# A change to a kernel

A Trainium2 kernel in raw Bass. Each change is traced through the code before it is run; then its result is given, and at the end why.

## The inputs

From the reference program:

~~~python
D_MODEL = 1024
BATCH = 1
SEQ = 1024
DEPTH = 1
H_R = 8
N_R = 64
C_R = H_R * N_R
DECAY_LORA = 64
AAA_LORA = 64
GATE_LORA = 128
RW_SIZES = (C_R, C_R, C_R, DECAY_LORA, AAA_LORA, GATE_LORA)
RW_COLS = sum(RW_SIZES)
LNX_EPS = 64e-5
H_M = 4
DK_M = 64
DV_M = 128
C_MQK = H_M * DK_M
C_MV = H_M * DV_M
ML_SIZES = (C_MQK, C_MQK, C_MV, C_MV, H_M, H_M)
ML_COLS = sum(ML_SIZES)
QK_CONV = 4
CHUNK = 64
GATE_CAP = 15.0
N_IN = RW_COLS + ML_COLS
D_MIX = C_R + C_MV
D_FF = 2816
FFN_CONV = 3
NORM_EPS = 1e-6
_first_inputs = first_inputs
_narrow_inputs = first_inputs
D_RNN = 1024
RNN_BLOCKS = 8
RNN_BLOCK_W = D_RNN // RNN_BLOCKS
CONV_W = 4
LRU_C = 8.0
N_HEADS = 8
QK_NOPE = 128
QK_ROPE = 64
QK_DIM = QK_NOPE + QK_ROPE
V_DIM = 128
Q_LORA = 256
KV_LORA = 256
ROPE_THETA = 10000.0
Q_BLOCK = 128
N_GROUPS = 8
EXPERTS_PER_GROUP = 8
N_EXPERTS = N_GROUPS * EXPERTS_PER_GROUP
TOP_K = 2
D_EXPERT = 256
MOE_BLOCK = 128
EPS = 1e-6
_drawn_inputs = setup_inputs
def setup_inputs(seed=0):
    out = dict(first_inputs(seed))
    for name, value in second_inputs(seed + 1).items():
        if name != "x":
            out[name + "_2"] = value
    return out
def setup_inputs(seed=0):
    import zlib
    import numpy as np
    out = dict(_drawn_inputs(seed))
    spreads = {}
    factors = {'conv_b_2': 7.234,
     'lru_ba_2': 64.0,
     'lru_bx_2': 64.0,
     'q_norm_g_2': 8.0,
     'kv_norm_g_2': 8.0,
     'qk_norm_q_g_2': 8.0,
     'qk_norm_k_g_2': 8.0,
     'router_bg_2': 64.0,
     'router_be_2': 64.0,
     'lru_wa_2': 4.461,
     'norm2_g_2': 4.715}
    for name, (base, spread) in spreads.items():
        noise = np.random.default_rng([zlib.crc32(name.encode()), seed]).standard_normal(out[name].shape)
        drawn = base * np.exp(spread * noise) if base else spread * noise
        out[name] = __import__('jax').numpy.asarray(drawn.astype(out[name].dtype))
    for name, factor in factors.items():
        out[name] = (out[name] * factor).astype(out[name].dtype)
    return out
~~~

## The kernel

This version passes the check below. Parts that the changes do not touch are left out, as marked.

~~~python
import math
from contextlib import ExitStack
import numpy as np
import concourse.bass as bass
from concourse import mybir
F32 = mybir.dt.float32
F32R = mybir.dt.float32r
I32 = mybir.dt.int32
U32 = mybir.dt.uint32
ALU = mybir.AluOpType
ACT = mybir.ActivationFunctionType
AX = mybir.AxisListType
P = 128
SEQ = 1024
HALF = 512
DM = 1024
DT = DM // P
ALIGN = 128
# ... lines 19 to 24 left out
    def sem(name):
        held.append(nc.alloc_semaphore(f"{prefix}_{name}"))
        return held[-1]
# ... lines 28 to 35 left out
def split_matmuls(pe, out, w_hi, w_lo, x_hi, x_lo, first, last, reopened=False):
# ... lines 37 to 39 left out
def keep_clock(pe, out, C, n, width=HALF):
# ... lines 41 to 48 left out
    at, table = 0, {}
# ... lines 50 to 54 left out
        table[name] = at
# ... lines 56 to 59 left out
    at, table = 0, {}
# ... lines 61 to 63 left out
        table[name] = at
        at += n
    return table, at
CONST, NCONST = _const_table()
# ... lines 68 to 104 left out
def lay_out(a):
# ... lines 106 to 108 left out
    L = {k: np.asarray(x)[0] for k, x in a.items() if k not in ("x", "norm_f_g", "positions_2")}
# ... lines 110 to 126 left out
    gates = np.concatenate([w_in[:, 3328:3332], z(28), w_in[:, 3332:3336], z(92)], 1)
# ... lines 128 to 139 left out
    router = np.concatenate([L["router_wg_2"], L["router_we_2"][:, turned_over]], 1)
    router = np.transpose(np.reshape(router, (8, P, 72)), (1, 0, 2)).reshape(P, 8 * 72)
    w13 = np.concatenate([L["exp_w1_2"], L["exp_w3_2"]], 2)
    w13 = np.ascontiguousarray(np.transpose(np.reshape(w13, (8, 8, 8, P, 512))[:, ::-1], (1, 0, 3, 2, 4))).reshape(64 * P, 4096)
    ew2 = np.ascontiguousarray(np.transpose(np.reshape(L["exp_w2_2"], (8, 8, 2, P, DM))[:, ::-1], (1, 0, 3, 2, 4))).reshape(64 * P, 2048)
# ... lines 145 to 157 left out
        self.eng, self.sem, self.n = eng, sem, 0
# ... lines 159 to 167 left out
def mlstm_stage(nc, proj, rows_src, dec_src, y_out, V, C):
# ... lines 169 to 174 left out
    with ExitStack() as ctx:
        sb = lambda n, s, d=F32: ctx.enter_context(nc.sbuf_tensor(f"ml_{n}", s, d, align_bytes=phase(s)))
        sem = stage_semaphores(nc, ctx, "ml")
# ... lines 178 to 188 left out
        den, den2, den_sq, v_sum, rms, inv = (sb(n, [P, DT]) for n in ("den", "den2", "den_sq", "v_sum", "rms", "inv"))
# ... lines 190 to 206 left out
        stored = [sem(f"stored{i}") for i in range(2)]
# ... lines 208 to 488 left out
CH = 64
NCH = SEQ // CH
def rwkv_scan_stage(nc, scr, masks, cat, first_w, early, have, V, C):
    NB, NL = SEQ // P, LEVELS - 1
    BUFS = 3
    BANK_T, BANK_X, BANK_Z, BANK_Y, BANK_S, BANK_M = 0, 2, 4, 5, 6, 7
    with ExitStack() as ctx:
        sb = lambda n, s, d=F32: ctx.enter_context(nc.sbuf_tensor(f"rs_{n}", s, d, align_bytes=phase(s)))
        sem = stage_semaphores(nc, ctx, "rs")
# ... lines 498 to 500 left out
        scale = sb("scale", [P, 4, NCH])
# ... lines 502 to 512 left out
        sq, rms, inv = (sb(n, [P, 4, 2, CH]) for n in ("sq", "rms", "inv"))
# ... lines 514 to 516 left out
        ahead = [(first_w[j], have["w_raw"][:, j, :], have["w_hi"][:, j, :], have["w_lo"][:, j, :]) for j in range(2)]
        ahead += [(cat[4 + k], c_raw[:, k, :], early[:, 0, k, :], early[:, 1, k, :]) for k in range(4)]
        ahead_loaded, ahead_hi, ahead_lo = [sem(f"ahead_loaded{i}") for i in range(len(ahead))], sem("ahead_hi"), sem("ahead_lo")
        ps = ctx.enter_context(nc.psum_tensor("rs_ps", [P, 8, 512], F32))
        loaded = [sem(f"loaded{i}") for i in range(BUFS)]
        kv_loaded = [sem(f"kv_loaded{i}") for i in range(BUFS)]
        stored = [sem("stored")]
# ... lines 524 to 540 left out
        half = lambda b, f: ps[:, b, f * 256:(f + 1) * 256].rearrange("p (m t) -> p m t", m=4)
# ... lines 542 to 914 left out
        def _(pool):
# ... lines 916 to 946 left out
            last = (NB - 1) % BUFS
# ... lines 948 to 961 left out
GROUPS = 3
SLOTS = 2 * GROUPS
# ... lines 964 to 969 left out
PAIRS = N_EXP // 2 + EXTRA + OVER_PAIRS
# ... lines 971 to 973 left out
def norm_dense_stage(nc, name, src, w, order, gain, eps_col, V, C, params, out, make_side, inner=None):
    KT, NH = DT, 2
    NT = len(order)
    vecs, consts, vecs_in, consts_in = params
    ones, ident = C[:, CONST["ones"]:CONST["ones"] + P], C[:, CONST["ident"]:CONST["ident"] + P]
    with ExitStack() as ctx:
        sb = lambda n, s, d=F32: ctx.enter_context(nc.sbuf_tensor(f"{name}_{n}", s, d, align_bytes=phase(s)))
        sem = stage_semaphores(nc, ctx, name)
# ... lines 982 to 997 left out
        rms, inv = sb("rms", [P, DT]), sb("inv", [P, DT])
# ... lines 999 to 1003 left out
        stored = [sem(f"stored{i}") for i in range(2)]
# ... lines 1005 to 1017 left out
        kept = [i for i in range(NT) if side.target(i) is None]
# ... lines 1019 to 1222 left out
def feed_stage(nc, cat, xT, w_out, w_up, w_down, x1, x2, gated, next_w, early, kept, V, C):
    KF, CHUNKS, READY, HK = 22, 3, 2, DT // 2
    K_ORDER = [4, 5, 6, 7, 0, 1, 2, 3]
    NP, RING = 7, 6
# ... lines 1227 to 1238 left out
    with ExitStack() as ctx:
        sb = lambda n, s, d=F32: ctx.enter_context(nc.sbuf_tensor(f"ff_{n}", s, d, align_bytes=phase(s)))
        sem = stage_semaphores(nc, ctx, "ff")
# ... lines 1242 to 1254 left out
        rms, inv = sb("rms", [P, DT]), sb("inv", [P, DT])
# ... lines 1256 to 1308 left out
        w_loaded, up_loaded, aux_loaded, x_loaded, stored, x1_stored, g_stored = (
            [sem(f"{n}{i}") for i in range(2)] for n in ("w_loaded", "up_loaded", "aux_loaded", "x_loaded", "stored", "x1_stored", "g_stored"))
# ... lines 1311 to 1328 left out
        def source(q):
            i, s = divmod(q, NP)
            ra, rb = up_raw[i % 2][:, 0, :], up_raw[i % 2][:, 1, :]
            of = sums_of if i else first_sums
# ... lines 1333 to 1951 left out
        def _(pool):
# ... lines 1953 to 1955 left out
            def combine(i, j):
                half = NP * (i - 1)
                ra, rb = up_raw[i % 2][:, 0, :], up_raw[i % 2][:, 1, :]
                of = sums_of if i else first_sums
# ... lines 1960 to 2063 left out
class RwkvSide(Side):
    def __init__(self, nc, lora, w_up_g, scr, proj, ml_rows, ml_dec, V, C, sb, sem, aux, ring, sq, sq_sum, acc_free):
        self.nc, self.lora, self.w_up_g, self.scr, self.V, self.C, self.aux, self.acc_free = nc, lora, w_up_g, scr, V, C, aux, acc_free
        self.proj, self.ml_rows, self.ml_dec = proj, ml_rows, ml_dec
        self.lora_w, self.upg_w = sb("lora_w", [P, 512]), sb("upg_w", [P, 512])
        self.pre, self.mine = sb("pre", [P, SEQ + 3]), sb("mine", [P, SEQ])
        self.wa, self.gl, self.kx, self.a_, self.g, self.reset = (sb(n, [P, SEQ]) for n in ("wa", "gl", "kx", "a", "g", "reset"))
# ... lines 2071 to 2092 left out
        self.v_stored, self.g_stored, self.kt_stored, self.last_stored = (sem(n) for n in ("v_stored", "g_stored", "kt_stored", "last_stored"))
# ... lines 2094 to 2112 left out
        self.o_buf, self.kept, self.stored = o_buf, kept, stored
# ... lines 2114 to 2136 left out
    def tensor(self, pe, i):
        nc, aux = self.nc, self.aux
        ones = self.C[:, CONST["head_ones"]:CONST["head_ones"] + P]
        half = lambda h: slice(h * HALF, (h + 1) * HALF)
# ... lines 2141 to 2248 left out
        nc, V = self.nc, self.V
# ... lines 2250 to 2303 left out
        nc, st, V, aux, acc_free = self.nc, self.st, self.V, self.aux, self.acc_free
# ... lines 2305 to 2414 left out
def second_projection_stage(nc, src, w, order, eps_col, V, C, out, inner_rows, have, lru_w, hg, positions, trig, kpe_at):
    KT, NT, NU, NS, CW = DT, len(order), (len(order) - 1) // 2, 3, 3 * P
# ... lines 2417 to 2427 left out
    with ExitStack() as ctx:
        sb = lambda n, s, d=F32: ctx.enter_context(nc.sbuf_tensor(f"in2_{n}", s, d, align_bytes=phase(s)))
        sem = stage_semaphores(nc, ctx, "in2")
# ... lines 2431 to 2441 left out
        rms, inv, inv_f, inv_sq, mean_2 = (sb(n, [P, DT]) for n in ("rms", "inv", "inv_f", "inv_sq", "mean_2"))
# ... lines 2443 to 2455 left out
        sp_, m8, m16, p8 = sb("sp", [P, 4, DT]), sb("m8", [P, DT]), sb("m16", [P, DT]), sb("p8", [P, DT])
# ... lines 2457 to 2460 left out
        stored, hg_stored, gate_w_loaded = ([sem(f"{n}{i}") for i in range(2)] for n in ("stored", "hg_stored", "gate_w"))
# ... lines 2462 to 2469 left out
        s_ready, q_hi, q_lo, used, p1_kept, taken, tile_done, last_ready, last_done = (
# ... lines 2471 to 3066 left out
def latent_attention_stage(nc, proj, latents, w_q, w_kv, trig, out, first_w, hg, ahead, places, V, C):
# ... lines 3068 to 3074 left out
    with ExitStack() as ctx:
        sb = lambda n, s, d=F32: ctx.enter_context(nc.sbuf_tensor(f"at_{n}", s, d, align_bytes=phase(s)))
        over = lambda n, place, s, d=F32: nc.alloc_sbuf_tensor_at(f"at_{n}", s, d, offset=place)
        sem = stage_semaphores(nc, ctx, "at")
# ... lines 3079 to 3116 left out
        stored = [sem(f"stored{i}") for i in range(2)]
# ... lines 3118 to 3328 left out
        def _(act):
# ... lines 3330 to 3336 left out
            def high_latent(k):
                act.wait_ge(x_loaded[k], 16)
                nc.scalar.activation(x_hi[:, k, :], x_raw[:, k, :], ACT.Copy, scale=V[:, gains[k]:gains[k] + 1]).then_inc(x_hi_done, 1)
            def square_latent(k):
                nc.scalar.activation(x_sq[:, k, :], x_raw[:, k, :], ACT.Square).then_inc(x_squared, 1)
            def take_query(g, f):
# ... lines 3343 to 3348 left out
                nc.scalar.activation(q_g[:, g % 2, fs(f)], q_bank(g, f), ACT.Copy, scale=col("qg_n")).then_inc(q_evicted, 1)
            def take_key(g, f):
# ... lines 3351 to 3356 left out
                nc.scalar.activation(k_g[:, g % 2, fs(f)], k_bank(g, f), ACT.Copy, scale=col("kg_n")).then_inc(k_evicted, 1)
# ... lines 3358 to 3365 left out
            def evict_values(j):
                i, t = divmod(j, NQ)
                act.wait_ge(v_made, j + 1)
                nc.scalar.activation(v_tok[:, 4 * i:4 * i + 4, t * P:(t + 1) * P], v_bank(j).rearrange("p (h d) -> p h d", h=4), ACT.Copy,
                                     scale=kv_inv[:, t:t + 1]).then_inc(v_copied, 1)
# ... lines 3371 to 3375 left out
            def rates(g):
                act.wait_ge(logs_ready, 2 * g + 2)
                nc.scalar.activation(k_sq[:, :], k_sq[:, :], ACT.Exp, scale=-0.5).then_inc(roots_ready, 1)
                if g:
                    act.wait_ge(scales_ready, g)
                nc.scalar.activation(q_inv[:, :], q_root[:, :], ACT.Exp, scale=-0.5).then_inc(roots_ready, 1)
            def probs(h, b):
# ... lines 3383 to 3387 left out
                nc.scalar.activation(pr[:, u, 0:w], score[:, u, 0:w], ACT.Exp, bias=bias[:, n:n + 1],
                                     scale=q_scale[:, h % 2, b:b + 1], accum_out=total[:, n:n + 1]).then_inc(prob_ready, 1)
# ... lines 3390 to 3416 left out
            nc.scalar.activation(kv_rms[:, :], ob[:, 0:NQ], ACT.Sqrt, bias=eps, scale=1.0 / LAT).then_inc(kv_rms_ready, 1)
# ... lines 3418 to 3462 left out
        def _(pe):
            last = [lambda: None]
# ... lines 3465 to 3494 left out
            def value(j):
                i, t = divmod(j, NQ)
                if i == 0:
                    if j >= 2:
                        pe.wait_ge(v_copied, j - 1)
                    if j == NQ - 1:
                        last[0] = lambda: pe.wait_ge(v_copied, NQ)
# ... lines 3502 to 3639 left out
                if b == 7 and g + 1 < H:
                    key(g + 1, 1)
                if (h, b, 1) in late_v:
                    value(late_v[h, b, 1])
            transposes(*every[-1])
            values(*every[-2])
            values(*every[-1])
def merge_stage(nc, hg, att, x2, f_rows, proj, w, br_a, router, router_b, w13, ew2, ahead, wide, at, kept, wa, wb, wa_loaded, wb_loaded, xb, gathered, u_tok, table,
                tok_id, y_id, gates, rms, blk_expert, ids_kept, V, C):
    NT, KT, READY = 3 * DT, DT, 2
    with ExitStack() as ctx:
        sb = lambda n, s, d=F32: ctx.enter_context(nc.sbuf_tensor(f"mr_{n}", s, d, align_bytes=phase(s)))
        sem = stage_semaphores(nc, ctx, "mr")
        tiles = lambda t: t[:, :].rearrange("p (k c) -> p k c", c=SEQ)
        w_raw, w_front, _, a_hi = ahead
        a_lo, b_hi, b_lo = (nc.alloc_sbuf_tensor_at(f"mr_{n}", [P, KT, SEQ], F32R, offset=at[n]) for n in ("a_lo", "b_hi", "b_lo"))
        x = tiles(wide["b_hi"])
# ... lines 3657 to 3675 left out
        def scratch(*shape):
            n = math.prod(shape)
            flat = wide["w"][:, used[0]:used[0] + n]
            used[0] += n
            return flat if len(shape) == 1 else flat.rearrange({2: "p (a b) -> p a b", 3: "p (a b c) -> p a b c"}[len(shape)],
                                                              **dict(zip("bc" if len(shape) == 3 else "b", shape[1:])))
# ... lines 3682 to 3719 left out
        stored = [sem(f"stored{i}") for i in range(2)]
# ... lines 3721 to 3723 left out
                             "acc_ready", "acc_free", "sig_ready"))
        rows_loaded, h0_ready = sem("rows_loaded"), sem("h0_ready")
        r_loaded, bias_loaded, wg_ready, sq_ready, sum_ready, ss_ready, rms_ready, rstd_ready, steps = (
            sem(n) for n in ("r_loaded", "bias_loaded", "wg_ready", "sq_ready", "sum_ready", "ss_ready", "rms_ready", "rstd_ready", "steps"))
        lp_ready, lgs_ready, lt_ready, tr_ready, tr_read, key_ready, exp_done = (
            sem(n) for n in ("lp_ready", "lgs_ready", "lt_ready", "tr_ready", "tr_read", "key_ready", "exp_done"))
        sum_w_ready, count_ready = sem("sum_w_ready"), sem("count_ready")
        hot_ready, rank_ready, bcol_ready, brow_ready, onehot_ready, slots_ready, ids_ready = (
            sem(n) for n in ("hot_ready", "rank_ready", "bcol_ready", "brow_ready", "onehot_ready", "slots_ready", "ids_ready"))
        ident = C[:, CONST["ident"]:CONST["ident"] + P]
        ones = C[:, CONST["ones"]:CONST["ones"] + P]
        iota = C[:, CONST["iota128"]:CONST["iota128"] + P]
        block = ctx.enter_context(nc.Block(no_gpsimd_drain=True))
        @block.sync
        def _(sp):
# ... lines 3739 to 3742 left out
            def weights(e, first):
                if first:
                    sp.dma_start(wa[e], w13[e * P:(e + 1) * P, :]).then_inc(wa_loaded[e], 16)
                else:
                    sp.dma_start(wb[e], ew2[e * P:(e + 1) * P, :]).then_inc(wb_loaded[e], 16)
            for k in range(READY, KT):
                if k >= 4:
                    sp.wait_ge(x_split, k - 3)
                sp.dma_start(raw[k % 4], hg[k]).then_inc(x_loaded[k % 4], 16)
            load(2)
            sp.wait_ge(x_split, KT)
            for k in range(KT):
                if k >= 2:
                    sp.wait_ge(b_split, k - 1)
                sp.dma_start(raw[k % 2], att[k]).then_inc(b_loaded[k % 2], 16)
# ... lines 3758 to 3771 left out
        def _(act):
# ... lines 3773 to 3775 left out
                    act.wait_ge(acc_ready, 2 * (j - 2))
                nc.scalar.copy(w_hi[j % 3], w_raw[:, j % 2, :]).then_inc(w_hi_done, 1)
            def gate(i):
                act.wait_ge(aux_loaded[i % 2], 16 * (i // 2 + 1))
                nc.scalar.activation(aux[:, i % 2, :], aux[:, i % 2, :], ACT.Sigmoid).then_inc(sig_ready, 1)
            act.dma_start(wg[:, :], router).then_inc(r_loaded, 16)
            act.dma_start(br[:, :], router_b.partition_broadcast(P)).then_inc(bias_loaded, 16)
            act.dma_start(rows_f[:, :], f_rows).then_inc(rows_loaded, 16)
            nc.scalar.copy(sum_w[:, 0, :], ones).then_inc(sum_w_ready, 1)
            nc.scalar.copy(sum_w[:, 1, :], C[:, CONST["before"]:CONST["before"] + P]).then_inc(sum_w_ready, 1)
            for k in range(READY, KT):
                act.wait_ge(x_loaded[k % 4], 16 * ((k - READY) // 4 + 1))
# ... lines 3788 to 3811 left out
            nc.scalar.activation(rms[:, :], ss[:, 0:DT], ACT.Sqrt,
                                 bias=C[:, CONST["eps6"]:CONST["eps6"] + 1], scale=1.0 / DM).then_inc(rms_ready, 1)
# ... lines 3814 to 3816 left out
            for t in range(DT):
                u = t % 2
                act.wait_ge(tr_ready, t + 1)
                nc.scalar.activation(ut[t], tr[:, 2 * u:2 * u + 2, :].rearrange("p a b -> p (a b)"), ACT.Copy,
                                     scale=rstd[:, t:t + 1]).then_inc(tr_read, 1)
                act.wait_ge(tr_read, t + 1)
                act.dma_start(u_tok[t * P:(t + 1) * P, :], ut[t]).then_inc(ut_stored[t], 16)
# ... lines 3824 to 3828 left out
            act.dma_start(table[:, 0:2, :], ids[:, N_EXP // 2 - 4:N_EXP // 2 - 2, :]).then_inc(ids_kept, 16)
            act.dma_start(table[:, 2:2 + OVER_PAIRS, :], ids[:, OVER_AT:, :]).then_inc(ids_kept, 16)
            act.dma_start(table[:, 2 + OVER_PAIRS:, :], ids[:, 0:4, :]).then_inc(ids_kept, 16)
        @block.tensor
        def _(pe):
# ... lines 3834 to 3890 left out
            pe.wait_ge(sum_w_ready, 2)
# ... lines 3892 to 3894 left out
            mm.then_inc(count_ready, 1)
# ... lines 3896 to 3913 left out
        def _(dve):
# ... lines 3915 to 3974 left out
            nc.vector.reciprocal(rstd[:, :], rms[:, :]).then_inc(rstd_ready, 1)
# ... lines 3976 to 3978 left out
            for b in range(2):
                half = slice(4 * b, 4 * b + 4)
# ... lines 3981 to 3995 left out
            dve.sem_inc(key_ready, 1)
# ... lines 3997 to 4009 left out
            dve.sem_inc(hot_ready, 1)
            st.link(tt(rat[:, :], m2[:, :], m1[:, :], ALU.subtract))
            dve.sem_inc(key_ready, 1)
# ... lines 4013 to 4021 left out
            dve.wait_ge(count_ready, 1)
# ... lines 4023 to 4082 left out
            dve.sem_inc(ids_ready, 1)
# ... lines 4084 to 4086 left out
            dve.sem_inc(ids_ready, 1)
# ... lines 4088 to 4107 left out
        def _(pool):
# ... lines 4109 to 4111 left out
            def load_br(n):
                pool.wait_ge(stored[n % 2], 16 * (n // 2 + 1))
                pool.dma_start(raw[n % 2], br_a[n]).then_inc(br_loaded[n % 2], 16)
            load_aux(0)
            load_aux(1)
            for i in range(DT):
                pool.wait_ge(acc_free, 2 * i + 2)
                pool.dma_start(br_a[i], o_buf[:, i % 2, :]).then_inc(stored[i % 2], 16)
# ... lines 4120 to 4127 left out
                    pool.wait_ge(m_ready, n + 1)
                    load_br(n + 2)
            for n in range(DT):
                pool.wait_ge(acc_free, 2 * (2 * DT + n) + 2)
                if n + 2 < DT:
                    load_aux(2 * DT + n + 2)
            pool.wait_ge(ids_ready, 1)
            for t in range(DT):
                pool.wait_ge(ut_stored[t], 16)
# ... lines 4137 to 4143 stand in the diff
    with ExitStack() as ctx:
        sb = lambda n, s, d=F32: ctx.enter_context(nc.sbuf_tensor(f"ex_{n}", s, d, align_bytes=phase(s)))
# ... lines 4146 to 4151 stand in the diff
        assert next_place(nc) <= kept_from - 512
        rows_at = lambda t: kept[:, KEPT[t], :]
        xp = ctx.enter_context(nc.psum_tensor("ex_xp", [P, 2, 512], F32))
        ap_ = ctx.enter_context(nc.psum_tensor("ex_ap", [P, 512], F32))
        hp = ctx.enter_context(nc.psum_tensor("ex_hp", [P, 512], F32))
        yp = ctx.enter_context(nc.psum_tensor("ex_yp", [P, 2, 512], F32))
        stored = [sem(f"stored{i}") for i in range(2)]
        i_loaded = [sem(f"i_loaded{i}") for i in range(2)]
        y_got = [[sem(f"y{j}_got{t}") for t in range(DT)] for j in range(2)]
        xp_ready, xT_ready, ap_ready, s1_ready, h_ready, hp_ready, hT_ready, yp_ready, y_low, y_high, wait_held = (
            sem(n) for n in ("xp_ready", "xT_ready", "ap_ready", "s1_ready", "h_ready", "hp_ready", "hT_ready", "yp_ready",
                             "y_low", "y_high", "wait_held"))
# ... lines 4164 to 4169 stand in the diff
        pair_at = dict(zip(plain, list(range(GROUPS)) + list(range(GROUPS + EXTRA, NP_))))
        pair_at.update({t: GROUPS + i for i, t in enumerate(DOUBLES)})
        passes = [(pair, t) for t in range(TAIL) for pair in [pair_at[t]] + [NP_ + i for i, d in enumerate(DOUBLES) if d == t]]
        NS = len(passes)
        last_of = {t: s for s, (_, t) in enumerate(passes)}
        coming = [pair for pair, _ in passes] + [TAIL, TAIL + 1]
# ... lines 4176 to 4178 left out
        BEFORE = {last_of[TAIL + q - GROUPS]: q for q in range(2)}
        LAST_GROUPS = ((TAIL + 2) % GROUPS, LOOP_GROUPS[0])
        wa_free, wb_free = ([sem(f"{n}_free{q}") for q in range(2)] for n in ("wa", "wb"))
        def rest(eng, body):
            n = eng.value_load(blk_expert[0:1, P:P + 1], min_val=1, max_val=MORE)
            with eng.Fori(0, n) as i:
# ... lines 4185 to 4190 stand in the diff
        def _(sp):
            def load(a_free, b_free, a_before, b_before, g, at):
                e = [sp.value_load(blk_expert[0:1, bass.ds(at + u, 1)], min_val=0, max_val=N_EXP - 1) for u in range(2)]
                for u in range(2):
# ... lines 4195 to 4197 left out
                    sp.dma_start(wa[s], w13[bass.ds(e[u] * P, P), :]).then_inc(wa_loaded[s], 16)
                for u in range(2):
# ... lines 4200 to 4202 left out
                    sp.dma_start(wb[s], ew2[bass.ds(e[u] * P, P), :]).then_inc(wb_loaded[s], 16)
            for p in range(2):
                sp.wait_ge(gathered[p], 16)
            for s in range(4, SLOTS):
                sp.dma_start(wa[s], w13[s * P:(s + 1) * P, :]).then_inc(wa_loaded[s], 16)
            for s in range(4, SLOTS):
                sp.dma_start(wb[s], ew2[s * P:(s + 1) * P, :]).then_inc(wb_loaded[s], 16)
            for t in range(GROUPS, TAIL):
                gone = last_of[t - GROUPS] + 1
                load(ap_ready, yp_ready, gone, gone, t % GROUPS, 2 * pair_at[t])
            n = rest(sp, lambda p, i, q: load(wa_free[q], wb_free[q], i + 1, i + 1, LOOP_GROUPS[q], 4 * i + 2 * (TAIL + q)))
            gone = last_of[TAIL + 2 - GROUPS] + 1
            load(ap_ready, yp_ready, gone, gone, LAST_GROUPS[0], 2 * NP_ - 4 + 2 * OVER_PAIRS)
# ... lines 4216 to 4223 stand in the diff
            sp.wait_ge(o_stored, 16 * DT)
        @block.gpsimd
        def _(pool):
            def gather(rows, q):
                pool.indirect_dma_start(xb[:, q, :], None, u_tok, bass.IndirectOffsetOnAxis(rows, 0), bounds_check=SEQ - 1,
                                        oob_is_err=False).then_inc(gathered[q], 16)
            def scatter(rows, q):
                pool.indirect_dma_start(y_tok, bass.IndirectOffsetOnAxis(rows, 0), yb[:, q, :], None, bounds_check=2 * SEQ - 1,
                                        oob_is_err=False).then_inc(stored[q], 16)
            def body(p, i, q):
                half = i + NS // 2
                pool.wait_ge(gathered[q], 16 * half + 16)
                pool.wait_ge(stored[q], 16 * half)
                pool.sem_inc(wait_held, 1)
                nc.gpsimd.tensor_copy(y_row[:, q:q + 1], idx[:, q, 1:2]).then_inc(row_kept, 1)
                pool.wait_ge(row_kept, 2 * (p - NS) + 1)
                pool.sem_inc(wait_held, 1)
                pool.wait_ge(i_loaded[q], 16 * i + 16)
                pool.sem_inc(wait_held, 1)
                nc.gpsimd.tensor_copy(idx[:, q, :], coming_idx[:, q, :]).then_inc(row_kept, 1)
                pool.wait_ge(row_kept, 2 * (p - NS) + 2)
                pool.sem_inc(wait_held, 1)
                pool.dma_start(coming_idx[:, q, :], table[:, bass.ds(2 * i + (q + 4), 1), :].rearrange("p a o -> p (a o)")).then_inc(i_loaded[q], 16)
                pool.wait_ge(xp_ready, p + 1)
                pool.sem_inc(wait_held, 1)
                gather(idx[:, q, 0:1].bitcast(U32), q)
                pool.wait_ge(y_low, p + 1)
                pool.wait_ge(y_high, p + 1)
                pool.sem_inc(wait_held, 1)
                scatter(y_row[:, q:q + 1].bitcast(U32), q)
            def note_rows(at, pair, q):
                nc.gpsimd.tensor_copy(at[:, q, 0:1], tok_id[:, pair:pair + 1]).then_inc(rows_in, 1)
                nc.gpsimd.tensor_copy(at[:, q, 1:2], y_id[:, pair:pair + 1]).then_inc(rows_in, 1)
            for s in range(NS):
# ... lines 4258 to 4260 left out
                if s == GROUPS:
                    for u in range(2):
                        note_rows(idx, TAIL + u, u)
                        note_rows(last_idx, TAIL + 2 + u, u)
                    pool.wait_ge(rows_in, 8)
                    pool.wait_ge(ids_kept, 48)
                    n = pool.value_load(blk_expert[0:1, P:P + 1], min_val=1, max_val=MORE)
                    pool.dma_start(table[:, bass.ds(2 * n, 2), :], last_idx[:, :, :]).then_inc(last_kept, 16)
# ... lines 4269 to 4284 stand in the diff
                pe.wait_ge(gathered[q], 16 * half + 16)
                if not fresh:
                    pe.wait_ge(xT_ready, p)
                for k in range(DT):
                    mm = pe.transpose(xp[:, k // 4, (k % 4) * P:(k % 4 + 1) * P], xb[:, q, k * P:(k + 1) * P], ident)
                mm.then_inc(xp_ready, 1)
            def body(p, half, q, g, uses, fresh=False, frees=None, last=False):
                pe.wait_ge(xT_ready, p + 1)
                for u in range(2):
                    pe.wait_ge(wa_loaded[2 * g + u], 16 * uses + 16)
                if not fresh:
                    pe.wait_ge(h_ready, p)
                for k in range(DT):
                    for u in range(2):
                        mm = pe.matmul(ap_[u * BS:(u + 1) * BS, :], xT[:, k * P + u * BS:k * P + (u + 1) * BS],
                                       wa[2 * g + u][:, k * 512:(k + 1) * 512], start=k == 0, stop=k == DT - 1)
                mm.then_inc(ap_ready, 1)
                if frees is not None:
                    pe.wait_ge(ap_ready, p + 1)
                    pe.sem_inc(wa_free[frees], 1)
                if not last:
                    turn(p + 1, half + q, 1 - q)
                pe.wait_ge(h_ready, p + 1)
                if not fresh:
                    pe.wait_ge(hT_ready, p)
                for k in range(2):
                    mm = pe.transpose(hp[:, k * P:(k + 1) * P], h[:, k * P:(k + 1) * P], ident)
                mm.then_inc(hp_ready, 1)
                pe.wait_ge(hT_ready, p + 1)
                for u in range(2):
                    pe.wait_ge(wb_loaded[2 * g + u], 16 * uses + 16)
                if not fresh:
                    pe.wait_ge(y_low, p)
                    pe.wait_ge(y_high, p)
                for n in range(2):
                    for k in range(2):
                        for u in range(2):
                            mm = pe.matmul(yp[u * BS:(u + 1) * BS, n, :], hT[:, k * P + u * BS:k * P + (u + 1) * BS],
                                           wb[2 * g + u][:, k * DM + n * 512:k * DM + (n + 1) * 512], start=k == 0, stop=k == 1)
                mm.then_inc(yp_ready, 1)
                if frees is not None:
                    pe.wait_ge(yp_ready, p + 1)
                    pe.sem_inc(wb_free[frees], 1)
            turn(0, 0, 0, True)
            for s, (_, t) in enumerate(passes):
                body(s, s // 2, s % 2, t % GROUPS, t // GROUPS, s == 0, BEFORE.get(s))
            n = rest(pe, lambda p, i, q: body(p, i + NS // 2, q, LOOP_GROUPS[q], i + LOOP_USES[q], False, q))
            body(2 * n + NS, n + NS // 2, 0, LAST_GROUPS[0], (TAIL + 2) // GROUPS)
# ... lines 4333 to 4339 stand in the diff
                nc.scalar.activation(s1[:, :], ap_[:, 0:FE], ACT.Silu).then_inc(s1_ready, 1)
                act.wait_ge(hp_ready, p + 1)
# ... lines 4342 to 4356 stand in the diff
        @block.vector
        def _(dve):
            gain = V[:, VEC["norm2_2"]:VEC["norm2_2"] + DT].unsqueeze(2).to_broadcast([P, DT, P])
            def x_copy(p, fresh=False):
                dve.wait_ge(xp_ready, p + 1)
                if not fresh:
                    dve.wait_ge(ap_ready, p)
                nc.vector.tensor_tensor(xT[:, :].rearrange("p (k c) -> p k c", k=DT), xp[:, :, :].rearrange("p a (k c) -> p (a k) c", c=P), gain,
                                        ALU.mult).then_inc(xT_ready, 1)
            def first_row(t):
                dve.wait_ge(y_got[0][t], 16)
                dve.wait_ge(scaled, t + 1)
                nc.vector.scalar_tensor_tensor(out=y_at(0, t), in0=y_at(0, t), scalar=gates[:, 0, t:t + 1], in1=rows_at(t),
                                               op0=ALU.mult, op1=ALU.add).then_inc(acc_ready, 1)
            def body(p, half, q, fresh=False, last=False):
                dve.wait_ge(s1_ready, p + 1)
# ... lines 4373 to 4405 stand in the diff
    ml_rows, ml_dec = scratch("ml_rows", 5, 4, SEQ), scratch("ml_dec", 4, 4)
    cat = scratch("cat", 8, P, SEQ)
    scr = {n: scratch(n, *s) for n, s in (("ar", (4, P, 2 * SEQ)), ("bt", (4, P, SEQ)), ("kt", (4, P, SEQ)), ("v", (4, P, SEQ)),
                                          ("bonus", (4, P, SEQ)), ("g", (4, P, SEQ)), ("scale", (4, P, NCH)))}
    x1, x2 = (scratch(n, DT, P, SEQ) for n in ("x1", "x2"))
    f_rows, gated = scratch("f_rows", P, SEQ), scratch("gated", 22, P, SEQ)
    proj2 = scratch("proj2", 37, P, SEQ)
# ... lines 4413 to 4418 stand in the diff
        gates = ctx.enter_context(nc.sbuf_tensor("gates", [P, 2, DT], F32))
        C = ctx.enter_context(nc.sbuf_tensor("consts_sb", [P, NCONST], F32, align_bytes=ALIGN))
        vecs_in, consts_in = (ctx.enter_context(nc.semaphore(n)) for n in ("vecs_in", "consts_in"))
        eps = CONST["eps6"]
        norm_dense_stage(nc, "in1", a["xT"], a["w_in"], RwkvSide.ORDER, VEC["norm1"], eps, V, C, (a["vecs"], a["consts"], vecs_in, consts_in), proj,
# ... lines 4424 to 4441 left out
        wide, at = {}, {}
        def widen(n, w):
            at[n] = next_place(nc)
            wide[n] = ctx.enter_context(nc.sbuf_tensor(f"wide_{n}", [P, w], F32, align_bytes=ALIGN))
# ... lines 4446 to 4448 left out
        xb = ctx.enter_context(nc.sbuf_tensor("ex_xb", [P, 2, DM], F32, align_bytes=ALIGN))
        ahead = (wide["w"][:, 0:2 * SEQ].rearrange("p (k c) -> p k c", c=SEQ),
# ... lines 4451 to 4453 left out
        tok_id, y_id = (ctx.enter_context(nc.sbuf_tensor(n, [P, PAIRS], I32)) for n in ("tok_id", "y_id"))
        rms = ctx.enter_context(nc.sbuf_tensor("row_rms", [P, DT], F32))
        blk_expert = ctx.enter_context(nc.sbuf_tensor("blk_expert", [1, P + 1], I32))
        for n in ("a_lo", "b_hi", "b_lo"):
            widen(n, 8192)
        wa = [wide[n][:, u * 4096:(u + 1) * 4096] for n in ("b_lo", "a_hi", "b_hi") for u in range(2)]
        wb = [wide["a_lo"][:, u * 2048:(u + 1) * 2048] for u in range(4)] + [wide["w"][:, u * 2048:(u + 1) * 2048] for u in range(2)]
        kept_from = next_place(nc) + 16 * SEQ
        kept = nc.alloc_sbuf_tensor_at("kept_rows", [P, DT, DM], F32, offset=kept_from)
        wa_loaded = [ctx.enter_context(nc.semaphore(f"wa_loaded{i}")) for i in range(SLOTS)]
        wb_loaded = [ctx.enter_context(nc.semaphore(f"wb_loaded{i}")) for i in range(SLOTS)]
        gathered = [ctx.enter_context(nc.semaphore(f"gathered{i}")) for i in range(2)]
# ... lines 4466 to 4472 stand in the diff
    nc = bacc.Bacc("TRN2", target_bir_lowering=False, num_devices=1)
    arrays = {f"in_{k}": v for k, v in lay_out(inputs).items()}
    aps = {k[3:]: nc.dram_tensor(k, v.shape, mybir.dt.from_np(v.dtype), kind="ExternalInput").ap() for k, v in arrays.items()}
    out = nc.dram_tensor("out", (SEQ, DM), F32, kind="ExternalOutput").ap()
# ... lines 4477 to 4479 left out
~~~

## The check

Each version is built for the chip and then run in the instruction-level simulator with its race detector on. The run must end, and the outputs must be finite and agree with the reference within bounds. A version can fail by a data race, a semaphore race, a deadlock, NaN or inf, wrong values, a read of memory that it has not written, or a refusal by the build. The simulator fills memory that was never written with NaN and refuses most reads of bytes that still belong to an earlier tile.

## Change 1, to the kernel above

~~~diff
--- before.py
+++ after.py
@@ -4137,7 +4137,7 @@
             for p in range(2):
                 pool.indirect_dma_start(xb[:, p, :], None, u_tok, bass.IndirectOffsetOnAxis(tok_id[:, p:p + 1].bitcast(U32), 0),
                                         bounds_check=SEQ - 1, oob_is_err=False).then_inc(gathered[p], 16)
-def expert_stage(nc, u_tok, table, w13, ew2, wa, wb, wa_loaded, wb_loaded, xb, gathered, y_tok, kept, kept_from, out, tok_id, y_id, gates, rms, blk_expert, ids_kept,
+def expert_stage(nc, u_tok, tok_scale, table, w13, ew2, wa, wb, wa_loaded, wb_loaded, xb, gathered, y_tok, kept, kept_from, out, tok_id, y_id, gates, rms, blk_expert, ids_kept,
                  V, C):
     FE = 256
     NP_ = N_EXP // 2
@@ -4146,6 +4146,7 @@
         sem = stage_semaphores(nc, ctx, "ex")
         idx, last_idx, y_row = sb("idx", [P, 2, 2], I32), sb("last_idx", [P, 2, 2], I32), sb("y_row", [P, 2], I32)
         coming_idx = sb("coming_idx", [P, 2, 2], I32)
+        scale, slot_scale, first_at = sb("scale", [P, DT, 3]), sb("slot_scale", [P, 3]), sb("first_at", [P, 1], I32)
         xT = sb("xT", [P, DT * P])
         s1, h, hT = sb("s1", [P, FE]), sb("h", [P, FE]), sb("hT", [P, 2 * P])
         yb = sb("yb", [P, 2, DM])
@@ -4164,6 +4165,9 @@
         last_kept = sem("last_kept")
         rows_in, acc_ready, o_ready, o_stored, row_kept, scaled = (
             sem(n) for n in ("rows_in", "acc_ready", "o_ready", "o_stored", "row_kept", "scaled"))
+        scale_ready, scale_stored, slot_clear, slot_got, first_ready, first_got, slot_ready, last_ready, last_stored = (
+            sem(n) for n in ("scale_ready", "scale_stored", "slot_clear", "slot_got", "first_ready", "first_got", "slot_ready", "last_ready",
+                             "last_stored"))
         ident = C[:, CONST["ident"]:CONST["ident"] + P]
         TAIL = NP_ - 4
         plain = [t for t in range(NP_) if t not in DOUBLES]
@@ -4185,6 +4189,7 @@
                 for q in range(2):
                     body(2 * i + NS + q, i, q)
             return n
+        slot_first, slot_rest = (wb[2 * ((TAIL + 1) % GROUPS) + u][:, 0:DM] for u in range(2))
         y_at = lambda j, t: wa[2 * ((TAIL + 1 + j) % GROUPS) + t // 4][:, (t % 4) * DM:(t % 4 + 1) * DM]
         block = ctx.enter_context(nc.Block(no_gpsimd_drain=True))
         @block.sync
@@ -4216,8 +4221,10 @@
             load(wa_free[0], wb_free[0], n + 1, n + 1, LAST_GROUPS[1], 2 * NP_ - 2 + 2 * OVER_PAIRS)
             rows = y_tok[:, :].rearrange("(t p j) d -> t p j d", p=P, j=2)
             for j in range(2):
-                for u in range(2):
-                    sp.wait_ge(stored[u], 16 * n + 16 * (NS // 2 + j))
+                sp.wait_ge(stored[0], 16 * n + 16 * (NS // 2 + j))
+                sp.sem_inc(wait_held, 1)
+                if j == 0:
+                    sp.wait_ge(stored[1], 16 * n + 16 * (NS // 2))
                     sp.sem_inc(wait_held, 1)
                 for t in range(DT):
                     sp.dma_start(y_at(j, t), rows[t, :, j, :]).then_inc(y_got[j][t], 16)
@@ -4269,16 +4276,33 @@
                 pool.wait_ge(y_low, s + 1)
                 pool.wait_ge(y_high, s + 1)
                 scatter(y_id[:, coming[s]:coming[s] + 1].bitcast(U32), q)
+                if s == GROUPS + 1:
+                    nc.gpsimd.memset(slot_scale[:, :], 0.0).then_inc(slot_clear, 1)
+                    pool.wait_ge(slot_clear, 1)
+                    pool.wait_ge(scale_stored, 16)
+                    pool.indirect_dma_start(slot_scale[:, :], None, tok_scale, bass.IndirectOffsetOnAxis(tok_id[:, NP_ - 1:NP_].bitcast(U32), 0),
+                                            bounds_check=SEQ - 1, oob_is_err=False).then_inc(slot_got, 16)
                 if s == 2 * GROUPS:
                     pool.wait_ge(last_kept, 16)
                     for u in range(2):
                         pool.dma_start(coming_idx[:, u, :], table[:, 2 + u, :]).then_inc(i_loaded[u], 16)
             n = rest(pool, body)
             for q in range(2):
-                pool.wait_ge(y_low, 2 * n + (NS + q + 1))
-                pool.wait_ge(y_high, 2 * n + (NS + q + 1))
+                pool.wait_ge(stored[q], 16 * n + 16 * (NS // 2))
                 pool.sem_inc(wait_held, 1)
-                scatter(y_id[:, TAIL + 2 + q:TAIL + 3 + q].bitcast(U32), q)
+            pool.wait_ge(first_ready, 1)
+            pool.indirect_dma_start(slot_first, None, y_tok, bass.IndirectOffsetOnAxis(first_at[:, 0:1].bitcast(U32), 0), bounds_check=2 * SEQ - 1,
+                                    oob_is_err=False).then_inc(first_got, 16)
+            pool.wait_ge(y_low, 2 * n + (NS + 1))
+            pool.sem_inc(wait_held, 1)
+            pool.wait_ge(y_high, 2 * n + (NS + 1))
+            pool.sem_inc(wait_held, 1)
+            scatter(y_id[:, TAIL + 2:TAIL + 3].bitcast(U32), 0)
+            pool.wait_ge(last_ready, 1)
+            pool.wait_ge(o_stored, 16 * DT)
+            pool.indirect_dma_start(out, bass.IndirectOffsetOnAxis(tok_id[:, NP_ - 1:NP_].bitcast(U32), 0), yb[:, 1, :], None, bounds_check=SEQ - 1,
+                                    oob_is_err=False).then_inc(last_stored, 16)
+            pool.wait_ge(last_stored, 16)
         @block.tensor
         def _(pe):
             def turn(p, half, q, fresh=False):
@@ -4333,7 +4357,7 @@
             body(2 * n + (NS + 1), n + NS // 2, 1, LAST_GROUPS[1], n + LOOP_USES[0], last=True)
         @block.scalar
         def _(act):
-            def body(p, half, q, fresh=False):
+            def body(p, half, q, fresh=False, last=False):
                 act.wait_ge(ap_ready, p + 1)
                 if not fresh:
                     act.wait_ge(h_ready, p)
@@ -4342,15 +4366,19 @@
                 if not fresh:
                     act.wait_ge(yp_ready, p)
                 nc.scalar.copy(hT[:, :], hp[:, 0:2 * P]).then_inc(hT_ready, 1)
+                if last:
+                    return
                 act.wait_ge(yp_ready, p + 1)
                 if not (isinstance(half, int) and half == 0):
                     act.wait_ge(stored[q], 16 * half)
                 nc.scalar.copy(yb[:, q, 0:512], yp[:, 0, :]).then_inc(y_low, 1)
+            act.wait_ge(scale_ready, 3)
+            act.dma_start(tok_scale[:, :].rearrange("(t p) c -> p t c", p=P), scale[:, :, :]).then_inc(scale_stored, 16)
             for s in range(NS):
                 body(s, s // 2, s % 2, s == 0)
             n = rest(act, lambda p, i, q: body(p, i + NS // 2, q))
             for q in range(2):
-                body(2 * n + (NS + q), n + NS // 2, q)
+                body(2 * n + (NS + q), n + NS // 2, q, last=q == 1)
             for t in range(DT):
                 act.wait_ge(o_ready, t + 1)
                 act.dma_start(out[t * P:(t + 1) * P, :], y_at(1, t)).then_inc(o_stored, 16)
@@ -4373,33 +4401,45 @@
                 if not fresh:
                     dve.wait_ge(hp_ready, p)
                 nc.vector.tensor_tensor(h[:, :], ap_[:, FE:2 * FE], s1[:, :], ALU.mult).then_inc(h_ready, 1)
-                if not last:
-                    x_copy(p + 1)
-                else:
-                    for t in range(LEAD):
-                        first_row(t)
+                if last:
+                    return
+                x_copy(p + 1)
                 dve.wait_ge(yp_ready, p + 1)
                 if not (isinstance(half, int) and half == 0):
                     dve.wait_ge(stored[q], 16 * half)
                 nc.vector.tensor_copy(yb[:, q, 512:], yp[:, 1, :]).then_inc(y_high, 1)
-            LEAD = 3
+            LEAD = 4
+            for c, of in enumerate((rms[:, :], gates[:, 0, :], gates[:, 1, :])):
+                nc.vector.tensor_copy(scale[:, :, c], of).then_inc(scale_ready, 1)
+            nc.vector.tensor_scalar(first_at[:, :], tok_id[:, NP_ - 1:NP_], 1, None, ALU.logical_shift_left).then_inc(first_ready, 1)
             x_copy(0, True)
             for s in range(NS):
                 body(s, s // 2, s % 2, s == 0)
                 if 1 <= s <= DT:
                     nc.vector.tensor_scalar(rows_at(s - 1), rows_at(s - 1), rms[:, s - 1:s], None, ALU.mult).then_inc(scaled, 1)
             n = rest(dve, lambda p, i, q: body(p, i + NS // 2, q))
-            for q in range(2):
-                body(2 * n + (NS + q), n + NS // 2, q, last=q == 1)
-            for t in range(LEAD, LEAD + 2):
+            body(2 * n + NS, n + NS // 2, 0)
+            dve.wait_ge(slot_got, 16)
+            nc.vector.tensor_scalar(slot_rest, xb[:, 1, :], slot_scale[:, 0:1], None, ALU.mult).then_inc(slot_ready, 1)
+            for t in range(LEAD):
+                first_row(t)
+            dve.wait_ge(first_got, 16)
+            dve.wait_ge(slot_ready, 1)
+            nc.vector.scalar_tensor_tensor(out=slot_rest, in0=slot_first, scalar=slot_scale[:, 1:2], in1=slot_rest, op0=ALU.mult,
+                                           op1=ALU.add).then_inc(slot_ready, 1)
+            body(2 * n + (NS + 1), n + NS // 2, 1, last=True)
+            for t in range(LEAD, DT):
                 first_row(t)
             for t in range(DT):
                 dve.wait_ge(y_got[1][t], 16)
                 dve.wait_ge(acc_ready, t + 1)
                 nc.vector.scalar_tensor_tensor(out=y_at(1, t), in0=y_at(1, t), scalar=gates[:, 1, t:t + 1], in1=y_at(0, t),
                                                op0=ALU.mult, op1=ALU.add).then_inc(o_ready, 1)
-                if t + LEAD + 2 < DT:
-                    first_row(t + LEAD + 2)
+            dve.wait_ge(yp_ready, 2 * n + (NS + 2))
+            dve.sem_inc(wait_held, 1)
+            dve.wait_ge(slot_ready, 2)
+            nc.vector.scalar_tensor_tensor(out=yb[:, 1, :], in0=yp[:, :, :].rearrange("p a b -> p (a b)"), scalar=slot_scale[:, 2:3], in1=slot_rest,
+                                           op0=ALU.mult, op1=ALU.add).then_inc(last_ready, 1)
 def program(nc, a, out):
     scratch = lambda name, *shape, d=F32: nc.dram_tensor(f"s_{name}", shape, d, kind="Internal").ap()
     proj = scratch("proj", 27, P, SEQ)
@@ -4413,6 +4453,7 @@
     hg, br_a, att = (scratch(n, DT, P, SEQ) for n in ("hg", "br_a", "att"))
     trig = scratch("trig", 3, P, SEQ)
     u_tok, y_tok = scratch("u_tok", SEQ, DM), scratch("y_tok", 2 * SEQ, DM)
+    tok_scale = scratch("tok_scale", SEQ, 3)
     table = scratch("table", P, OVER_PAIRS + 6, 2, d=I32)
     with ExitStack() as ctx:
         V = ctx.enter_context(nc.sbuf_tensor("vecs_sb", [P, NVEC], F32))
@@ -4466,7 +4507,7 @@
         ids_kept = ctx.enter_context(nc.semaphore("ids_kept"))
         merge_stage(nc, hg, att, x2, f_rows, proj2, [a["w_rnn_o"], a["w_mla_o"], a["w_out2"]], br_a, a["router"], a["router_b"], a["w13"], a["ew2"],
                     ahead, wide, at, kept, wa, wb, wa_loaded, wb_loaded, xb, gathered, u_tok, table, tok_id, y_id, gates, rms, blk_expert, ids_kept, V, C)
-        expert_stage(nc, u_tok, table, a["w13"], a["ew2"], wa, wb, wa_loaded, wb_loaded, xb, gathered, y_tok, kept, kept_from, out, tok_id, y_id, gates, rms, blk_expert, ids_kept, V, C)
+        expert_stage(nc, u_tok, tok_scale, table, a["w13"], a["ew2"], wa, wb, wa_loaded, wb_loaded, xb, gathered, y_tok, kept, kept_from, out, tok_id, y_id, gates, rms, blk_expert, ids_kept, V, C)
 def kernel(**inputs):
     import concourse.bacc as bacc
     from concourse.bass_utils import run_bass_kernel_spmd
~~~

### Trace

1. Hunks in diff order.
 - `expert_stage` gains `tok_scale`.
 - New SBUF tiles: `scale` [P,8,3], `slot_scale` [P,3], `first_at` [P,1], about 112 bytes per partition.
 - Nine new semaphores.
 - `slot_first, slot_rest` are views of `wb`.
 - `sp`: the `j=1` fetch waits on `stored[0]` only.
 - `pool`: gathers `slot_scale` at `s == GROUPS + 1`, gathers `slot_first` from `y_tok`, keeps only the `TAIL+2` scatter, and scatters `yb[:, 1, :]` straight into `out`.
 - `act`: the last body stops before the `yb` copy; a DMA of `scale` into `tok_scale` is added.
 - `dve`: builds `scale` and `first_at`, forms `slot_rest`, moves the first rows, and ends with a read of `yp` into `yb[:, 1, :]`.
 - `program`: `tok_scale` scratch, [SEQ,3].

2. Sizes and groups. `w13` is reshaped to 64 experts, so `NP_` = 32 and `TAIL` = 28, with `GROUPS` = 3. `(TAIL+1)%3` = 2, so `slot_first` = `wb[4][:,0:1024]` and `slot_rest` = `wb[5][:,0:1024]`. `y_at(0,t)` is in `wa[4..5]` and `y_at(1,t)` in `wa[0..1]`, since `(TAIL+2)%3` = 0. `LAST_GROUPS[0]` is 0. `LOOP_GROUPS` is defined in lines left out; the loop's loads at `TAIL+q` suggest (1,2), which makes the last pass group 1. It then uses `wa[2..3]` and `wb[2..3]`, apart from all the reused tiles.

3. Is `wb[5]` still read when DVE writes `slot_rest`? Its last user is pass 2n+NS-1. DVE has finished `body(2 * n + NS, ...)`, which waits `yp_ready` to 2n+NS+1. That covers it. For `wb[4]`, pool waits `stored[q]` to 16n+16*(NS//2) for both q. The q=1 scatter of pass 2n+NS-1 follows its `y_low`/`y_high`, hence its matmuls. No later load aims at group 2. Closed.

4. Is `xb[:, 1, :]` the last pair's rows when DVE reads it? `body(2n+NS)` calls `x_copy(2n+NS+1)`, which waits `xp_ready` at 2n+NS+2. PE transposed `xb[:,1]` only after `gathered[1]`. No later gather enters that half. `last_idx` holds `TAIL + 2 + u`, so q=1 is pair 31, the same column as `tok_id[:, NP_ - 1:NP_]`. Closed.

5. `slot_scale`: memset, `slot_clear` wait, `scale_stored` wait, gather, `slot_got` wait in DVE. `scale_ready` receives three increments and act waits for 3. Empty slots keep 0.0 and stale finite rows of `xb` and `wb[4]`; their final scatter drops out by `bounds_check`. `first_at` is an int32 logical shift on DVE with an integer immediate; the Trainium skill states that logical shifts are exact on the raw lane. The empty-slot sentinel is in lines left out; any value that stays at or above 2048 after the shift is skipped.

6. Does the new order deadlock? DVE before the last `h` waits on `slot_got`, `y_got[0][0..3]` and `first_got`. `y_got[0]` needs both `stored` at 16n+16*(NS//2), from loop scatters. `first_got` needs the same plus `first_ready`, incremented at DVE's start. The scatter of pair 30 needs `y_low`/`y_high` = 2n+NS+1, both made by bodies already issued. PE's last pass waits `y_low` and `y_high` at p = 2n+NS+1, exactly the totals reached without the last copies. `sp`'s second fetch needs `stored[0]` one step further, given by that scatter. No cycle.

7. Is `yb[:, 1, :]` free for DVE's last write, now that `stored[q]` is not waited in the last body? DVE waited `first_got`, which pool issued only after `stored[1]` reached its final 16n+16*(NS//2). That orders the earlier scatter's read. Act's older write was consumed by it. The `yp` read waits `yp_ready` 2n+NS+2; one tensor input is PSUM and the other SBUF, which the Trainium skill's PSUM page allows. Act no longer touches `yp`. Closed.

8. Increments on `stored[0]`: pool has waited both `stored` values before issuing the pair-30 scatter, so sp's `j=0` threshold cannot be met by a partial increment. The `j=1` threshold is that scatter's full 16. `slot_ready` goes 1, 2 and is waited at 1 and 2. `acc_ready` reaches 8: 4 from the early rows, 4 from `range(LEAD, DT)`. Closed.

9. `slot_first` gather against the pair-30 scatter on `y_tok`: the gather is not waited before the scatter is issued, and the Trainium skill says one engine's DMAs are not ordered. Rows read are `tok<<1`, even. The passing code fetches even rows while the last two pairs are still to be scattered, so those pairs write odd rows. The layout supports this: `[:, ::-1]` with the transpose puts an expert at (7-b)*8+group, so pairs 30 and 31 hold b=0, the end of every group's order. Disjoint rows, no race.

10. `out`: act writes all eight blocks, pool waits `o_stored` to 128 and only then scatters pair 31's rows, then waits `last_stored`. Rows end as rest + gate0*first + gate1*last, the right formula: `xb` rows are rstd-scaled and `slot_scale[:,0]` holds `rms`. The final value is therefore right.

11. Who now writes the odd rows of `y_tok` for tokens in pair 31? Before, `for q in range(2)` scattered `y_id[:, TAIL + 2 + q...]`, so q=1 wrote them. Now only `y_id[:, TAIL + 2:TAIL + 3]` is scattered. `y_tok` is a fresh scratch, passed only to `expert_stage`, and overflow passes carry other slots. So the row 2*tok+1 of each pair-31 token is never written.

12. Is that row still read? Yes: `for j in range(2)` and `for t in range(DT)`: `sp.dma_start(y_at(j, t), rows[t, :, j, :])` fetches all 128 odd rows of each block. For a block with such a token, the partition of that token receives the NaN fill. DVE then executes `out=y_at(1, t), in0=y_at(1, t), scalar=gates[:, 1, t:t + 1], ..., in1=y_at(0, t)`, where NaN times a gate plus a number is NaN, and act sends it into `out`. The later scatter repairs the final array but not the path. An empty pair 31 would escape; router results are not printed, but 1024 tokens with two choices each over 64 experts make emptiness unlikely.

13. Weighing. Ordering, semaphore counts, tile reuse and the final numbers close in steps 3 to 10. The remaining fault is the fetch of never-written `y_tok` rows, met on every schedule if pair 31 holds any token. It shows as NaN in the DVE combination and in the first write of `out`, before `last_stored`. It would be harmless only if NaN in passing were tolerated or the scratch were not NaN-filled. The forecast is NaN on the way, with an unwritten-memory report as the neighbouring form.

Verdict before the run: it produces NaN or inf (chance of passing: 36 in 100).

### Result

The version produced NaN or inf.

~~~text
NonfiniteError: s_y_tok has 4096 nan elements, 3.125%
~~~

## Trying a fix

Steps 11 and 12 found it: the odd `y_tok` rows of pair 31's tokens have no writer. In `s_y_tok`, 4096 NaN elements are four rows of 1024, and 3.125% makes the base 131072, one 128-row fetch. A finite write must land before the second fetch, and `yb[:, 1, :]` must stay unchanged until then.

~~~diff
--- before.py
+++ after.py
@@ -4222,8 +4222,6 @@
             rows = y_tok[:, :].rearrange("(t p j) d -> t p j d", p=P, j=2)
             for j in range(2):
-                sp.wait_ge(stored[0], 16 * n + 16 * (NS // 2 + j))
-                sp.sem_inc(wait_held, 1)
-                if j == 0:
-                    sp.wait_ge(stored[1], 16 * n + 16 * (NS // 2))
+                for u in range(2):
+                    sp.wait_ge(stored[u], 16 * n + 16 * (NS // 2 + j))
                     sp.sem_inc(wait_held, 1)
                 for t in range(DT):
@@ -4291,4 +4289,5 @@
                 pool.wait_ge(stored[q], 16 * n + 16 * (NS // 2))
                 pool.sem_inc(wait_held, 1)
+            scatter(y_id[:, TAIL + 3:TAIL + 4].bitcast(U32), 1)
             pool.wait_ge(first_ready, 1)
             pool.indirect_dma_start(slot_first, None, y_tok, bass.IndirectOffsetOnAxis(first_at[:, 0:1].bitcast(U32), 0), bounds_check=2 * SEQ - 1,
@@ -4438,4 +4437,6 @@
             dve.wait_ge(yp_ready, 2 * n + (NS + 2))
             dve.sem_inc(wait_held, 1)
+            dve.wait_ge(stored[1], 16 * n + 16 * (NS // 2 + 1))
+            dve.sem_inc(wait_held, 1)
             dve.wait_ge(slot_ready, 2)
             nc.vector.scalar_tensor_tensor(out=yb[:, 1, :], in0=yp[:, :, :].rearrange("p a b -> p (a b)"), scalar=slot_scale[:, 2:3], in1=slot_rest,
~~~

The added scatter puts finite results of an earlier pass into the missing rows, and the restored waits hold the second fetch until they land. The direct scatter into `out` still replaces the provisional rows. DVE waits for the same count before overwriting `yb[:, 1, :]`; pool issues the scatter without needing DVE's final work, so no cycle arises. The risks are a hidden race among indirect DMAs or a fault in the final `out` scatter, neither reached before; passing is likelier. Chance of passing: 77 in 100.

The patched version passed the check.

The run confirms that pair 31's rows need a writer before the second fetch; the patched version was not run on a chip. By the code the added rows are replaced in `out`, so the final array is what it was and the patch mainly quiets the check. It gives up the dropped scatter and the one-semaphore fetch wait, and adds a DVE wait. No hunk was tested alone.

## Why change 1 failed

The rule comes from the stated check: memory never written holds NaN, and the message shows it applied to a DRAM source of a DMA. Before the change, `for q in range(2)` scattered both last pairs, and the second fetch waited on both `stored` counts. By the code, stray bytes on a chip would be discarded too: the combination stays within a partition, and the indirect DMA overwrites those `out` rows (not run).

The trace in hindsight. The forecast was right. Step 11 decided it, and step 12 names the fetch that still reads the row. Step 13 is false in "It shows as NaN in the DVE combination and in the first write of `out`": the message names `s_y_tok`, the source of the fetch, so the check stopped there, before DVE. The later course that step 12 tells, through DVE and act into `out`, was not reached either.

The result settles that the last pair is not empty and that NaN in passing is not tolerated. Step 2 guessed `LOOP_GROUPS`. Step 5 left the empty-slot sentinel open. `y_id` is filled in lines left out, so step 9 inferred the odd rows from the passing code's fetch of the even rows, with the weight layout as support, and step 11 and the patch rest on that. The patched version supports step 9: its first fetch, of the even rows, does not wait for the added scatter, and the run passes.

To carry over. When a scatter is replaced by a direct path to the output, list every bulk read of the old scratch tensor and check that each row still has a writer that lands before the read, even where the values read are later overwritten.
